# A change to a kernel

A Trainium2 kernel in Tile. Each change is traced through the code before it is run; then its result is given, and at the end why.

## The inputs

From the reference program:

~~~python
D_MODEL = 1024
BATCH = 1
SEQ = 512
DEPTH = 1
CHUNK = 64
Q_BLOCK = 128
N_MEM = 256
HEAD_DIM = 64
A_HEADS = 4
A_QK_DIM = HEAD_DIM
A_V_DIM = 2 * HEAD_DIM
B_HEADS = 8
B_DIM = HEAD_DIM
B_LEFT_CHUNKS = 8
B_BAND = B_LEFT_CHUNKS + 1
REL_CLIP = 128
C_HEADS = 4
C_DIM = 128
D_FF = 2816
ROPE_THETA = 10000.0
EPS = 1e-6
NEG = -1e30
N_BRANCH = 3
A_Q = A_HEADS * 2 * A_QK_DIM
A_V = A_HEADS * A_V_DIM
B_W = B_HEADS * B_DIM
C_W = C_HEADS * C_DIM
BRANCH_W = 512
IN_COLS = 2 * A_Q + A_V + 3 * B_W + C_W
kernel_name = "hybrid_streaming_diff_chunk_mem_layer"
_first_inputs = setup_inputs
_narrow_inputs = setup_inputs
~~~

The reference program's inputs, by name, type and shape:

~~~text
x: float32 [1, 512, 1024]
mem: float32 [1, 256, 1024]
ffn1_norm: float32 [1, 1024]
ffn1_wg: float32 [1, 1024, 2816]
ffn1_wu: float32 [1, 1024, 2816]
ffn1_wd: float32 [1, 2816, 1024]
mix_norm: float32 [1, 1024]
w_in: float32 [1, 1024, 3584]
a_q_norm: float32 [1, 64]
a_k_norm: float32 [1, 64]
a_lambda: float32 [1, 4, 64]
a_sub_norm: float32 [1, 128]
b_q_norm: float32 [1, 64]
b_k_norm: float32 [1, 64]
b_rel_bias: float32 [1, 8, 257]
mem_norm: float32 [1, 1024]
w_mem_kv: float32 [1, 1024, 1024]
c_q_norm: float32 [1, 128]
c_k_norm: float32 [1, 128]
w_gate: float32 [1, 1024, 3072]
b_gate: float32 [1, 3072]
w_branch: float32 [1, 3, 512, 1024]
w_out: float32 [1, 1024, 1024]
ffn2_norm: float32 [1, 1024]
ffn2_wg: float32 [1, 1024, 2816]
ffn2_wu: float32 [1, 1024, 2816]
ffn2_wd: float32 [1, 2816, 1024]
final_norm: float32 [1, 1024]
~~~

## The kernel

This version passes the check below. Parts that the changes do not touch are left out, as marked.

~~~python
import math
from contextlib import ExitStack
import numpy as np
import concourse.bass as bass
import concourse.tile as tile
from concourse import mybir
from concourse.masks import make_identity
from concourse._compat import with_exitstack
F32 = mybir.dt.float32
F32R = mybir.dt.float32r
AF = mybir.ActivationFunctionType
ALU = mybir.AluOpType
AX = mybir.AxisListType
PSUM = bass.MemoryType.PSUM
P = 128
D = 1024
S = 512
NT = S // P
ND = D // P
DFF = 2816
NF = DFF // P
NM = 256
NMT = NM // P
EPS = 1e-6
NEG = -1e30
AHEAD = 600
PLAN_C0 = "p2 c.qt p2 c.sc p2 f4 c.sc2 p3 f2 c.qt f2 c.pt f4 c.pv"
PLAN_C = "c.sc f1 p2 u.ot c.ot p2 u.pt c.sc2 p2 u.qt p3 c.qt f1 u.sc f1 c.pt f1 u.pv f1 c.pv"
PLAN_A = "c.sc p2 c.ot c.sc2 p3 u.pt p2 u.qt u.ot p2 c.pt f2 u.sc f1 u.pv c.pv f3"
PLAN_B = "p5 u.pt p2 u.qt u.ot p2 f1 u.sc f1 u.pv f4"
PLAN_END = "p2 u.ot p1 u.pt p1 u.qt f1 u.sc f1 u.pv"
WARM = 32
CHUNKS = (4, 6, 6, 6)
HS = S // 2
LAMBDA_INIT = 0.8 - 0.6 * math.exp(-0.3 * 0)
C_SCALE = 128 ** -0.5
@with_exitstack
def layer_kernel(ctx: ExitStack, tc: tile.TileContext, a: dict, out: bass.AP):
    nc = tc.nc
    base = ctx.enter_context(tc.tile_pool(name="base", bufs=1))
    pp = ctx.enter_context(tc.tile_pool(name="pp", bufs=1, space=PSUM, reuse_waits="tile"))
    BANKS = {"s": 2, "g": 2, "p": 1, "o": 1, "t": 2}
    def f32(ap):
        return ap.bitcast(F32)
    def bank(tag):
        return pp.tile([P, 512], F32, tag=tag, name="ps_" + tag, bufs=BANKS[tag])
    turn = [0]
    def pair():
        tags = (("s", "s"), ("g", "g"), ("p", "o"))[turn[0] % 3]
        turn[0] += 1
        return [bank(t) for t in tags]
    def buf4k(name):
        return base.tile([P, 1024], F32, tag="raw", name=name, bufs=6)
    def split(raw, hi, lo, engine=None):
        nc.scalar.copy(out=hi, in_=raw)
        (engine or nc.vector).tensor_tensor(out=lo, in0=raw, in1=f32(hi), op=ALU.subtract)
    norm_pool = [None]
    def scratch(name):
        if isinstance(norm_pool[0], list):
            parts = norm_pool[0]
            parts.append(parts.pop(0))
            return parts[-1]
        pool, tag, bufs = norm_pool[0]
        return pool.tile([P, 1024], F32, tag=tag, name=name, bufs=bufs)
    def load(src, n):
        raw = buf4k("wraw")[:, :n]
        dst = raw
        if len(src.shape) == 3:
            dst = raw.rearrange("p (a b) -> p a b", a=src.shape[1])
        nc.sync.dma_start(out=dst, in_=src)
        return raw
    def weight(src, n, pool=None, tags=("whi", "wlo"), bufs=4, raw=None, engine=None):
        if raw is None:
            raw = load(src, n)
        hi, lo = ((pool or base).tile([P, 1024], F32R, tag=t, name=t, bufs=bufs)[:, :n] for t in tags)
        split(raw, hi, lo, engine)
        return hi, lo
    def mm3(ps, st, mv, first, last):
        nc.tensor.matmul(ps, lhsT=st[0], rhs=mv[0], start=first, stop=False)
        nc.tensor.matmul(ps, lhsT=st[0], rhs=mv[1], start=False, stop=False)
        return nc.tensor.matmul(ps, lhsT=st[1], rhs=mv[0], start=False, stop=last)
    def tiny(name, n=8, bufs=4):
        return base.tile([P, 8], F32, tag="y_" + name, name=name, bufs=bufs)[:, :n]
    def rsqrt(ms, who=""):
        n = ms.shape[-1]
        rs = tiny("rs" + who, n)
        nc.gpsimd.tensor_tensor(out=rs, in0=ms, in1=mhalf[:, :n], op=ALU.pow)
        return rs
    def rsqrt_mean(ss, n, inv, who):
        ms = tiny("ms" + who, n)
        nc.vector.tensor_scalar(out=ms, in0=ss, scalar1=inv, scalar2=EPS, op0=ALU.mult, op1=ALU.add)
        return rsqrt(ms, who)
    def load_gain(name):
        g = scratch("gain")
        nc.sync.dma_start(out=g, in_=a[name].partition_broadcast(P))
        return g[:, :512], g[:, 512:]
    def square_half(src, dump, ss):
        nc.scalar.activation(out=dump, in_=src, func=AF.Square, scale=1.0 / 32.0, accum_out=ss)
    def norm_half(xn, src, rs, gain, dh):
        d = slice(dh * 512, dh * 512 + 512)
        nc.vector.scalar_tensor_tensor(out=xn[:, d], in0=src[:, d], scalar=rs, in1=gain[dh],
                                       op0=ALU.mult, op1=ALU.mult)
    def transpose_half(xn, hh, hl, t, dh):
        ps = bank("t")
        for k in range(4):
            c = (dh * 4 + k) * P
            nc.tensor.transpose(ps[:, k * P:(k + 1) * P], xn[:, c:c + P], ident)
        cols = slice(t * P, (t + 1) * P)
        split(ps.rearrange("p (k t) -> p k t", k=4), hh[:, dh * 4:dh * 4 + 4, cols], hl[:, dh * 4:dh * 4 + 4, cols])
    def norm_T(src, ss, gain, h, t):
        ms = tiny("ms", 1)
        nc.vector.tensor_scalar(out=ms, in0=ss[:, 0:1], scalar1=EPS, scalar2=ss[:, 1:2], op0=ALU.add, op1=ALU.add)
        rs = rsqrt(ms)
        xn = scratch("xn")
        for dh in range(2):
            norm_half(xn, src, rs, gain, dh)
            transpose_half(xn, h[0], h[1], t, dh)
    def right_pool(name):
        return tc.tile_pool(name=name, bufs=1, side="right", reuse_waits="tile")
    def new_M(pool):
        mh, ml = (pool.tile([P, 7, 4, HS], F32R, name=n) for n in ("mhi", "mlo"))
        return {i: (mh[:, i - 1], ml[:, i - 1]) for i in range(1, 8)}
    quarters = [0]
    def quarter():
        quarters[0] += 1
        return base.tile([P, 1024], F32, tag=("w4", "kx")[quarters[0] % 2], name="quarter", bufs=2)
    def k4(ap):
        return ap.rearrange("p (k t) -> p k t", k=4)
    class Operands:
        def __init__(self, M, raw):
            self.M, self.raw = M, raw
        def rows(self, src, ss, gain, t):
            ms = tiny("ms", 1)
            nc.vector.tensor_scalar(out=ms, in0=ss[:, 0:1], scalar1=EPS, scalar2=ss[:, 1:2], op0=ALU.add, op1=ALU.add)
            rs = rsqrt(ms)
            xn = scratch("xn")
            for dh in range(2):
                norm_half(xn, src, rs, gain, dh)
                ps = bank("t")
                for k in range(4):
                    c = (dh * 4 + k) * P
                    nc.tensor.transpose(ps[:, k * P:(k + 1) * P], xn[:, c:c + P], ident)
                nc.scalar.copy(out=self.raw[dh][:, :, t * P:(t + 1) * P], in_=k4(ps))
            self.combine(t)
        def combine(self, t):
            M, (r0, r1) = self.M, self.raw
            sub = nc.vector.tensor_tensor
            cols, first = slice(t * P, (t + 1) * P), slice(t % 2 * P, (t % 2 + 1) * P)
            def part(i, raw, c):
                split(raw, M[i][0][:, :, c], M[i][1][:, :, c])
            if t < 2:
                part(1, r0[:, :, cols], cols)
                part(2, r1[:, :, cols], cols)
                return
            if t == 2:
                self.t1, self.t2 = k4(quarter()), k4(quarter())
            t1, t2 = self.t1, self.t2
            sub(out=t1[:, :, first], in0=r0[:, :, cols], in1=r0[:, :, first], op=ALU.subtract)
            sub(out=t2[:, :, first], in0=r1[:, :, cols], in1=t1[:, :, first], op=ALU.subtract)
            part(6, t2[:, :, first], first)
            if t == 3:
                lo, hi = slice(0, HS), slice(HS, S)
                split(t1, *M[5])
                t3, t4 = k4(quarter()), k4(quarter())
                sub(out=t3, in0=r1[:, :, hi], in1=r0[:, :, hi], op=ALU.subtract)
                split(t3, *M[7])
                sub(out=t4, in0=r1[:, :, lo], in1=t2, op=ALU.subtract)
                split(t4, *M[4])
                split(r1[:, :, hi], *M[3])
    def squares(src):
        ss = tiny("ss", 2)
        dump = scratch("sq")
        for dh in range(2):
            d = slice(dh * 512, dh * 512 + 512)
            square_half(src[:, d], dump[:, d], ss[:, dh:dh + 1])
        return ss
    Mp = right_pool("M1")
    M1 = new_M(Mp.__enter__())
    memp = tc.tile_pool(name="memp", bufs=1, reuse_waits="tile")
    norm_pool[0] = (memp.__enter__(), "norm", 3)
    x_dram = nc.dram_tensor("x_mid", (S, D), F32, kind="Internal").ap()
    x_sb = base.tile([P, NT, D], F32, tag="xy", name="x_sb")
    x_v = a["x"].rearrange("(t p) d -> p t d", p=P)
    w1_raw = []
    for t in range(NT):
        nc.sync.dma_start(out=x_sb[:, t, :], in_=x_v[:, t, :])
        if t == 0:
            gain1 = load_gain("ffn1_norm")
        elif t < 3:
            w1_raw.append(load(a["ffn1_w1"][0, t - 1], 1024))
    ident = base.tile([P, P], F32, name="ident")
    make_identity(nc, ident)
    identr = base.tile([P, P], F32R, name="identr")
    nc.vector.tensor_copy(out=identr, in_=ident)
    mhalf = base.tile([P, 8], F32, name="mhalf")
    nc.vector.memset(mhalf, -0.5)
    warm = bank("s")
    for _ in range(WARM):
        nc.tensor.transpose(warm[:, 0:P], ident, ident)
    def add_rows(x_sb, acc, t, dh, scale, after=None, after_half=None, sss={}):
        d = slice(dh * 512, dh * 512 + 512)
        nc.vector.scalar_tensor_tensor(out=x_sb[:, t, d], in0=acc, scalar=scale, in1=x_sb[:, t, d],
                                       op0=ALU.mult, op1=ALU.add)
        if after:
            if dh == 0:
                sss[t] = tiny("sst", 2)
            square_half(x_sb[:, t, d], acc, sss[t][:, dh:dh + 1])
            if dh == 1:
                after(t, sss[t])
            elif after_half:
                after_half(t)
    def add_product(x_sb, stat, nk, w, scale, after, rest_tags):
        chunks = [(k, 2) for k in range(0, nk, 2)]
        ntail = 3
        for dh in range(2):
            d = slice(dh * 512, dh * 512 + 512)
            acc = pair() + pair()
            def chunk(c, *where):
                k0, n = c
                src = w[k0 * P:(k0 + n) * P, d].rearrange("(k p) d -> p k d", p=P)
                return weight(src, n * 512, *where)
            def mms(t, c, wc):
                k0, n = c
                for k in range(n):
                    mm3(acc[t], stat(k0 + k, t), (wc[0][:, k * 512:k * 512 + 512], wc[1][:, k * 512:k * 512 + 512]),
                        k0 + k == 0, k0 + k == nk - 1)
# ... lines 227 to 232 left out
            for t in range(NT):
                for c, wc in rest:
                    mms(t, c, wc)
                add_rows(x_sb, acc[t], t, dh, scale, after)
    class Job:
        def __init__(self, prep, run, blocks=1):
            self.prep, self.run, self.blocks = prep, run, blocks
    def run_jobs(jobs, ring):
        made = alive = 0
        for n, job in enumerate(jobs):
            while made < len(jobs) and (made <= n or alive + jobs[made].blocks <= ring):
                alive += jobs[made].blocks
                jobs[made].got = jobs[made].prep() if jobs[made].prep else None
                made += 1
            with tc.manual_schedule(engines={mybir.EngineType.PE}):
                job.run(job.got)
            alive -= job.blocks
    def ffn(pre, x_sb, M, fp, after, raws=None, before_last=None, after_half=None):
        w1 = a[pre + "_w1"]
        wd = a[pre + "_wd"]
        RING = 6
        spot = [0]
        def block(raw):
            spot[0] += 1
            if spot[0] % RING < 4:
                return weight(None, 1024, raw=raw)
            return weight(None, 1024, fp, ("fhi", "flo"), RING - 4, raw=raw)
        def mm7(ps, blk, m, first):
            for j in range(2):
                c = slice(j * HS, (j + 1) * HS)
                for k in range(4):
                    o = slice((j * 4 + k) * P, (j * 4 + k + 1) * P)
                    st, mv = tuple(w[:, o] for w in blk), tuple(v[:, k, :] for v in M[m])
                    for n, (x, y) in enumerate(((st[0], mv[0]), (st[0], mv[1]), (st[1], mv[0]))):
                        nc.tensor.matmul(ps[:, c], lhsT=x, rhs=y, start=first and j + k + n == 0,
                                         stop=k == 3 and n == 2, skip_group_check=True)
        class Item:
            def __init__(self, ft, G, g0, raws):
                self.ft, self.G, self.g0 = ft, G, g0
                self.raws = list(raws or [])
                self.pr = [None, None]
            def raw(self, i):
                while len(self.raws) <= i:
                    n = len(self.raws)
                    self.raws.append(load(w1[self.ft + n // 2, n % 2], 1024))
                return self.raws[i]
            def prep(self, p):
                add = nc.vector.tensor_tensor
                if p == 1:
                    return block(self.raw(0))
                if p == 2:
                    return block(self.raw(1))
                if p == 6:
                    self.s1, self.s2 = quarter(), quarter()
                    add(out=self.s1, in0=self.raw(2), in1=self.raw(3), op=ALU.add)
                    add(out=self.s2, in0=self.s1, in1=self.raw(0), op=ALU.subtract)
                    return block(self.s2)
                if p == 5:
                    got = block(self.s1)
                    self.s4 = quarter()
                    add(out=self.s4, in0=self.raw(1), in1=self.s2, op=ALU.subtract)
                    return got
                if p == 7:
                    s3 = quarter()
                    add(out=s3, in0=self.raw(0), in1=self.raw(2), op=ALU.subtract)
                    return block(s3)
                if p == 4:
                    return block(self.raw(3))
                return block(self.s4)
            def snap(self):
                v = fp.tile([P, 512], F32, tag="snap", name="snap", bufs=3)
                nc.scalar.copy(out=v, in_=self.y)
                return v
            def plus(self, ps, v):
                c = fp.tile([P, 512], F32, tag="cc", name="cc", bufs=3)
                nc.vector.tensor_tensor(out=c, in0=ps, in1=v, op=ALU.add)
                return c
            def gated(self, c, f, th):
                if self.pr[f] is None:
                    self.pr[f] = fp.tile([P, S], F32, tag="pr", name="pr", bufs=3)
                    self.n = 0
                sg = fp.tile([P, HS], F32, tag="sg", name="sg", bufs=2)
                nc.scalar.activation(out=sg, in_=c[:, :HS], func=AF.Silu)
                pr, cols = self.pr[f], slice(th * HS, (th + 1) * HS)
                nc.vector.tensor_tensor(out=pr[:, cols], in0=sg, in1=c[:, HS:], op=ALU.mult)
            def done(self, f):
                split(self.pr[f], *(v[:, self.g0 + f, :] for v in self.G))
            def run(self, p, blk):
                if p == 1:
                    self.y = bank("s")
                    mm7(self.y, blk, 1, True)
                    self.p1 = self.snap()
                elif p == 2:
                    x = bank("g")
                    mm7(x, blk, 2, True)
                    self.gated(self.plus(x, self.p1), 0, 0)
                elif p == 6:
                    mm7(self.y, blk, 6, False)
                    self.u2 = self.snap()
                elif p == 5:
                    self.z = bank("p" if self.ft // 2 % 2 else "o")
                    mm7(self.z, blk, 5, True)
                elif p == 7:
                    mm7(self.y, blk, 7, False)
                    self.u3 = self.snap()
                    self.gated(self.plus(self.z, self.u3), 1, 1)
                elif p == 4:
                    mm7(self.y, blk, 4, False)
                    self.gated(self.y, 1, 0)
                    self.done(1)
                else:
                    mm7(self.z, blk, 3, False)
                    self.gated(self.plus(self.z, self.u2), 0, 1)
                    self.done(0)
        def product(item, p):
            return Job(lambda: item.prep(p), lambda blk: item.run(p, blk))
        ft = 0
        for n, nf in enumerate(CHUNKS):
            last = n == len(CHUNKS) - 1
            G = [fp.tile([P, 6, S], F32R, tag=t, name=t) for t in ("gh", "gl")]
            items = [Item(ft + i, G, i, raws if ft + i == 0 else None) for i in range(0, nf, 2)]
            w = wd[ft * P:(ft + nf) * P, :]
            order = []
            if ft == 0:
                order += [(items[0], 1), (items[0], 2), (items[1], 1), (items[1], 2)]
            else:
                order += [(items[0], 1), (items[0], 2)]
            for i, item in enumerate(items):
                order += [(item, 6), (item, 5), (item, 7)]
                if i + 1 < len(items) and not (ft == 0 and i == 0):
                    order += [(items[i + 1], 1)]
                if ft == 0 and i == 0:
                    order += [(item, 4), (item, 3)]
                elif i + 1 < len(items):
                    order += [(item, 4), (item, 3), (items[i + 1], 2)]
            jobs = [product(*o) for o in order]
            end = [product(items[-1], 4), product(items[-1], 3)]
            z, other = ("p", "o") if (ft + nf) // 2 % 2 == 0 else ("o", "p")
            for dh in range(2):
                d = slice(dh * 512, dh * 512 + 512)
                acc = []
                def chunk(k, d=d):
                    return weight_block(w[k * P:(k + 2) * P, d].rearrange("(k p) d -> p k d", p=P))
                def weight_block(src):
                    return block(load(src, 1024))
                def mms(t, k0, wc, acc, G=G, nf=nf):
                    for k in range(k0, k0 + 2):
                        o = slice((k - k0) * 512, (k - k0) * 512 + 512)
                        mm3(acc[t], tuple(g[:, k, t * P:(t + 1) * P] for g in G), (wc[0][:, o], wc[1][:, o]),
                            k == 0, k == nf - 1)
                def banks(acc, dh=dh, z=z, other=other):
                    acc.extend(bank(t) for t in (("g", "g", "s", other) if dh == 0 else ("s", z, "g", "g")))
                if dh == 0 or not last:
                    def run(wc, k, acc=acc, mms=mms, banks=banks, nf=nf, dh=dh, last=last):
                        if k == 0:
                            banks(acc)
                        for t in range(NT):
                            mms(t, k, wc, acc)
                            if k == nf - 2:
                                add_rows(x_sb, acc[t], t, dh, 0.5, after if last else None, after_half)
                    for k in range(0, nf, 2):
                        jobs.append(Job(lambda k=k, chunk=chunk: chunk(k), lambda wc, k=k, run=run: run(wc, k)))
                        if dh == 0 and k == 0:
                            jobs += end
                else:
# ... lines 398 to 403 left out
                    for t in range(NT):
                        for i, wc in enumerate(ws):
                            mms(t, 2 * i, wc, acc)
                        add_rows(x_sb, acc[t], t, dh, 0.5, after)
            run_jobs(jobs, RING)
            ft += nf
    def new_G_as_raw(fp):
        return [fp.tile([P, 6, S], F32R, tag=t, name=t).bitcast(F32)[:, 0:4, :] for t in ("gh", "gl")]
    fpool = tc.tile_pool(name="ffn1", bufs=1, reuse_waits="tile")
# ... lines 413 to 417 left out
    def mem_rows():
# ... lines 419 to 421 left out
        mix_in["h"] = tuple(p.tile([P, ND, S], F32R, name=n) for n in ("hh", "hl"))
        mix_in["mTp"] = right_pool("mTp")
        p = mix_in["mTp"].__enter__()
        mix_in["mT"] = [p.tile([P, ND, NM], F32R, name=n) for n in ("mh", "ml")]
        gain = load_gain("mem_norm")
        for t in range(NMT):
            mt = scratch("mt")
            nc.sync.dma_start(out=mt, in_=a["mem"][t * P:(t + 1) * P, :])
            norm_T(mt, squares(mt), gain, mix_in["mT"], t)
    def row_mix(t, ss):
        if t == 0:
            mix_in["g"] = load_gain("mix_norm")
        norm_T(x_sb[:, t, :], ss, mix_in["g"], mix_in["h"], t)
        nc.sync.dma_start(out=x_dram[t * P:(t + 1) * P, :], in_=x_sb[:, t, :])
    ffn("ffn1", x_sb, M1, fp, row_mix, raws=w1_raw, before_last=mem_rows)
    h2, mT = mix_in["h"], mix_in["mT"]
    fpool.__exit__(None, None, None)
    memp.__exit__(None, None, None)
    memp = tc.tile_pool(name="memw", bufs=1, reuse_waits="tile")
    mem_pool = memp.__enter__()
    def heads(ap, n):
        return ap.rearrange("p (h d) -> p h d", h=n)
    def rows_product(acc, actT, w, c0, **where):
        for c in range(4):
            wc = weight(w[c * 256:(c + 1) * 256, c0:c0 + 512].rearrange("(k p) n -> p k n", p=P), 1024, **where)
            for t, ps in enumerate(acc):
                for j in range(2):
                    k, o = 2 * c + j, slice(j * 512, j * 512 + 512)
                    mm3(ps, tuple(m[:, k, t * P:(t + 1) * P] for m in actT), (wc[0][:, o], wc[1][:, o]),
                        k == 0, k == ND - 1)
        return acc
    def head_norm(src, dst, sq):
        nh, hd = src.shape[1], src.shape[2]
        nc.scalar.activation(out=sq, in_=src, func=AF.Square)
        ss = tiny("hss", nh)
        nc.vector.tensor_reduce(out=ss, in_=sq, axis=AX.X, op=ALU.add)
        rs = rsqrt_mean(ss, nh, 1.0 / hd, "h")
        nc.vector.tensor_tensor(out=dst, in0=src, in1=rs.unsqueeze(2).broadcast_to([P, nh, hd]), op=ALU.mult)
    def norm4(ps, yn, sq, gain):
        head_norm(heads(ps, 4), heads(yn, 4), heads(sq, 4))
        v = heads(yn, 4)
        nc.vector.tensor_tensor(out=v, in0=v, in1=gain.unsqueeze(1).broadcast_to([P, 4, 128]), op=ALU.mult)
        return yn
    def heads_T(yn, dst, cols):
        ps = bank("t")
        for h in range(4):
            nc.tensor.transpose(ps[:, h * P:(h + 1) * P], yn[:, h * P:(h + 1) * P], ident)
        split(heads(ps, 4), dst[0][:, :, cols], dst[1][:, :, cols])
    mem_w = dict(pool=mem_pool, tags=("mwh", "mwl"), bufs=2)
    gck, gcq = (mem_pool.tile([P, P], F32, name="gc" + n) for n in "kq")
    for g, n in ((gck, "k"), (gcq, "q")):
        nc.sync.dma_start(out=g, in_=a[f"c_{n}_norm"].partition_broadcast(P))
    mkT = [base.tile([P, 4, NM], F32R, tag="w4", name=n, bufs=2) for n in ("mkh", "mkl")]
    mk_ps = rows_product([bank("s") for _ in range(NMT)], mT, a["w_mem_kv"], 0, **mem_w)
    for t in range(NMT):
        yn = mem_pool.tile([P, 512], F32, tag="mk", name="mk", bufs=3)
        sq = mem_pool.tile([P, 512], F32, tag="mk", name="mksq", bufs=3)
        heads_T(norm4(mk_ps[t], yn, sq, gck), mkT, slice(t * P, (t + 1) * P))
    cq_ps = rows_product([bank(t) for t in ("p", "g", "g", "o")], h2, a["w_in"], 3072)
    y_sb = base.tile([P, ND, S], F32, tag="xy", name="y_sb")
    c_rows = y_sb[:, ND - NT:, :]
    for t in range(NT):
        sq = mem_pool.tile([P, 512], F32, tag="mk", name="cqsq", bufs=3)
        norm4(cq_ps[t], c_rows[:, t, :], sq, gcq)
    lam = mem_pool.tile([P, 512], F32, tag="mk", name="lam", bufs=3)
    la = lam[:, 0:256].rearrange("p (u v d) -> p u v d", u=2, v=2)
    nc.sync.dma_start(out=la, in_=a["a_lambda"].rearrange("(u v) d -> u v d", u=2).partition_broadcast(P))
    lp = heads(lam[:, 256:384], 2)
    nc.vector.tensor_tensor(out=lp, in0=la[:, :, 0, :], in1=la[:, :, 1, :], op=ALU.mult)
    le = base.tile([P, 4], F32, name="le")
    nc.vector.tensor_reduce(out=le[:, 0:2], in_=lp, axis=AX.X, op=ALU.add)
    nc.scalar.activation(out=le[:, 0:2], in_=le[:, 0:2], func=AF.Exp)
    nlam = le[:, 2:3]
    nc.vector.tensor_scalar(out=nlam, in0=le[:, 1:2], scalar1=-LAMBDA_INIT, scalar2=le[:, 0:1],
                            op0=ALU.add, op1=ALU.subtract)
    mv_ps = rows_product([bank("s") for _ in range(NMT)], mT, a["w_mem_kv"], 512, **mem_w)
    mv = base.tile([P, NMT, 512], F32, tag="kx", name="mv", bufs=2)
# ... lines 499 to 503 left out
    mix_o = tc.tile_pool(name="mixo", bufs=1, reuse_waits="tile")
    mo = mix_o.__enter__()
    mix = tc.tile_pool(name="mix", bufs=1, reuse_waits="tile")
    mp = mix.__enter__()
    def bcast(name, src, n):
        g = mp.tile([P, n], F32, name=name)
        nc.sync.dma_start(out=g, in_=src.partition_broadcast(P))
        return g
    gsub = bcast("gsub", a["a_sub_norm"], 128)
    nc.vector.tensor_scalar(out=gsub, in0=gsub, scalar1=1.0 - LAMBDA_INIT, scalar2=None, op0=ALU.mult)
    gb = mp.tile([P, 2, 64], F32, name="gb")
    ga = mp.tile([P, 2, 64], F32, name="ga")
    for g, pre in ((ga, "a"), (gb, "b")):
        nc.sync.dma_start(out=g[:, 0, :], in_=a[pre + "_q_norm"].partition_broadcast(P))
        nc.sync.dma_start(out=g[:, 1, :], in_=a[pre + "_k_norm"].partition_broadcast(P))
        nc.vector.tensor_scalar(out=g[:, 0, :], in0=g[:, 0, :], scalar1=0.125, scalar2=None, op0=ALU.mult)
    cg = mp.tile([P, NT, 2, 64], F32, name="cg")
    sg = mp.tile([P, NT, 2, 64], F32, name="sg")
    rope = a["rope"].rearrange("(t p) c j -> p t c j", p=P)
    for c in range(2):
        nc.sync.dma_start(out=cg[:, :, c, :], in_=rope[:, :, 0, :])
        nc.sync.dma_start(out=sg[:, :, c, :], in_=rope[:, :, 1, :])
        nc.gpsimd.tensor_tensor(out=cg[:, :, c, :], in0=cg[:, :, c, :],
                                in1=ga[:, c, :].unsqueeze(1).broadcast_to([P, NT, 64]), op=ALU.mult)
        for hf in range(2):
            o, i = slice(hf * 32, hf * 32 + 32), slice(32 - hf * 32, 64 - hf * 32)
            nc.gpsimd.tensor_tensor(out=sg[:, :, c, o], in0=sg[:, :, c, o],
                                    in1=ga[:, c, i].unsqueeze(1).broadcast_to([P, NT, 32]), op=ALU.mult)
    hb = mp.tile([P, 24], F32, name="hb")
    with nc.allow_non_contiguous_dma(reason="3072 words, once"):
        nc.sync.dma_start(out=hb, in_=a["b_gate"].rearrange("(n p) -> p n", p=P))
    nc.vector.tensor_scalar(out=hb, in0=hb, scalar1=0.5, scalar2=None, op0=ALU.mult)
    def p_tile(name):
        return mp.tile([P, 512], F32, tag="p", name=name, bufs=4)
    def pT_tile(name):
        return mp.tile([P, 512], F32, tag="pT", name=name, bufs=2)
    def proj_rows(ps, chunks, t, n):
        cols = slice(t * P, (t + 1) * P)
        for k in range(ND):
            w = chunks[k // 2]
            o = slice((k % 2) * n, (k % 2) * n + n)
            mm3(ps[:, :n], (h2[0][:, k, cols], h2[1][:, k, cols]), (w[0][:, o], w[1][:, o]), k == 0, k == ND - 1)
            yield
    def new_oT(name):
        return (mo.tile([P, 4, S], F32R, tag="oh", name=name + "h", bufs=2),
                mo.tile([P, 4, S], F32R, tag="ol", name=name + "l", bufs=2))
    def p_transposed(pt, n):
        ps = bank("t")
        for j in range(n):
            nc.tensor.transpose(ps[:, j * P:(j + 1) * P], pt[:, j * P:(j + 1) * P], ident)
        pT = pT_tile("pT")
        nc.scalar.copy(out=pT[:, :n * P], in_=ps[:, :n * P])
        return pT
    class MemStep:
        def __init__(self, i):
            self.i = i
            self.qs = slice(i * P, (i + 1) * P)
        def qt(self):
            self.cq = [mp.tile([P, 4, P], F32R, tag="gt", name=n, bufs=2) for n in ("cqh", "cql")]
            heads_T(c_rows[:, self.i, :], self.cq, slice(0, P))
        def sc(self):
            self.sum = tiny("csum", 4)
            self.pts = []
            self.scores(0)
        def sc2(self):
            self.scores(1)
        def scores(self, hp):
# ... lines 571 to 576 left out
            nc.vector.tensor_reduce(out=nm, in_=sv, axis=AX.X, op=ALU.max, negate=True)
            nc.vector.tensor_scalar(out=nm, in0=nm, scalar1=C_SCALE, scalar2=None, op0=ALU.mult)
            pt = p_tile("p")
            for j in range(2):
                h = 2 * hp + j
                nc.scalar.activation(out=heads(pt, 2)[:, j, :], in_=sv[:, j, :], func=AF.Exp, scale=C_SCALE,
                                     bias=nm[:, j:j + 1], accum_out=self.sum[:, h:h + 1])
            self.pts.append(pt)
        def pt(self):
            self.pT = [p_transposed(pt, 4) for pt in self.pts]
        def pv(self):
            self.o = bank("s")
            for hp, pT in enumerate(self.pT):
                for j in range(4):
                    h, m = 2 * hp + j // NMT, j % NMT
                    hs = slice(h * P, (h + 1) * P)
                    nc.tensor.matmul(self.o[:, hs], lhsT=pT[:, j * P:(j + 1) * P], rhs=mv[:, m, hs],
                                     start=m == 0, stop=m == NMT - 1)
            nc.vector.reciprocal(out=self.sum, in_=self.sum)
            self.ot_sb = c_rows[:, self.i, :]
            nc.vector.tensor_tensor(out=heads(self.ot_sb, 4), in0=heads(self.o, 4),
                                    in1=self.sum.unsqueeze(2).broadcast_to([P, 4, P]), op=ALU.mult)
        def ot(self):
            ps = bank("t")
            for h in range(4):
                nc.tensor.transpose(ps[:, h * P:(h + 1) * P], self.ot_sb[:, h * P:(h + 1) * P], ident)
            split(heads(ps, 4), oc[0][:, :, self.qs], oc[1][:, :, self.qs])
    class Unit:
        def __init__(self, u):
            self.u, self.isa = u, u < 4
            self.ws = None
        def start(self):
            self.ws = [weight(a["w_u"][self.u, c], 768) for c in range(4)]
            self.qk = mo.tile([P, 4, S], F32R, tag="qk", name="qk", bufs=2)
            self.kx = base.tile([P, 2, S], F32R, tag="kx", name="kx", bufs=2)
            self.v = mp.tile([P, NT, P], F32, tag="vt", name="vt", bufs=2)
            if not self.isa:
                self.wb = base.tile([P, 2, 512], F32, tag="w4", name="wb", bufs=2)
                for c in range(2):
                    nc.sync.dma_start(out=self.wb[:, c, :], in_=a["relb"][(self.u - 4) * 2 + c])
                nc.gpsimd.memset(self.wb[0:64, :, 448:512], NEG)
    class UnitStep:
        def __init__(self, unit, i):
            self.un, self.i = unit, i
            self.qs = slice(i * P, (i + 1) * P)
        def proj(self):
# ... lines 623 to 627 left out
            with tc.high_priority(offset=AHEAD):
                x = heads(ps[:, 0:256], 4)
                sq = mp.tile([P, 4, 64], F32, tag="squ", name="squ", bufs=2)
                nc.scalar.activation(out=sq, in_=x, func=AF.Square)
                nc.scalar.copy(out=un.v[:, t, :], in_=ps[:, 256:384])
                ss = tiny("hss", 4)
                nc.vector.tensor_reduce(out=ss, in_=sq, axis=AX.X, op=ALU.add)
                rs = rsqrt_mean(ss, 4, 1.0 / 64, "h")
                y2 = mp.tile([P, 4, 64], F32, tag="y2", name="y2", bufs=2)
                xq, y2q = (v.rearrange("p (g c) d -> p g c d", g=2) for v in (x, y2))
                def rep(tab):
                    return tab.unsqueeze(2).broadcast_to([P, 2, 2, tab.shape[-1]])
                if un.isa:
                    yb = mp.tile([P, 4, 64], F32, tag="yb", name="yb", bufs=2)
                    ybq = yb.rearrange("p (g c) d -> p g c d", g=2)
                    for hf in range(2):
                        o, i = slice(hf * 32, hf * 32 + 32), slice(32 - hf * 32, 64 - hf * 32)
                        nc.vector.tensor_tensor(out=ybq[:, :, :, o], in0=xq[:, :, :, i], in1=rep(sg[:, t, :, o]),
                                                op=ALU.mult)
                    nc.vector.tensor_tensor(out=y2q, in0=xq, in1=rep(cg[:, t, :, :]), op=ALU.mult)
                    nc.vector.tensor_tensor(out=y2, in0=y2, in1=yb, op=ALU.add)
                else:
                    nc.vector.tensor_tensor(out=y2q, in0=xq, in1=rep(gb), op=ALU.mult)
                nc.vector.tensor_tensor(out=y2, in0=y2, in1=rs.unsqueeze(2).broadcast_to([P, 4, 64]), op=ALU.mult)
                hl = mp.tile([P, 4, 3, 64], F32R, tag="hl3", name="hl3", bufs=2)
                nc.scalar.copy(out=hl[:, :, 0, :], in_=y2)
                nc.vector.tensor_tensor(out=hl[:, :, 1, :], in0=y2, in1=f32(hl[:, :, 0, :]), op=ALU.subtract)
                nc.scalar.copy(out=hl[:, 2:4, 2, :], in_=y2[:, 2:4, :])
            self.hl = hl
        def qt(self):
            un, hl, qs = self.un, self.hl, self.qs
            p1 = bank("t")
            for c in range(4):
                nc.tensor.transpose(p1[:, c * P:(c + 1) * P].bitcast(F32R),
                                    hl[:, c, 0:2, :].rearrange("p a b -> p (a b)"), identr)
            nc.scalar.copy(out=un.qk[:, :, qs], in_=heads(p1, 4))
            p2 = bank("t")
            for c in range(2):
                nc.tensor.transpose(p2[:, c * P:(c + 1) * P].bitcast(F32R),
                                    hl[:, 2 + c, 1:3, :].rearrange("p a b -> p (a b)"), identr)
            nc.vector.tensor_copy(out=un.kx[:, :, qs], in_=heads(p2[:, 0:256], 2))
        def sc(self):
# ... lines 670 to 673 left out
            for c in range(2):
                s_ps = bank("s")
                q = un.qk[:, c, qs]
                for j, k in enumerate((un.qk[:, 2 + c, :nk], un.kx[:, c, :nk])):
                    out_ = s_ps[:, :nk]
                    if i == 0:
                        k, out_ = k.unsqueeze(1).broadcast_to([P, 2, P]), heads(s_ps[:, :256], 2)
                    nc.tensor.matmul(out_, lhsT=q, rhs=k, start=j == 0, stop=j == 1)
                pt = p_tile("p")[:, :nk]
                self.pts.append(pt)
                nm = tiny("nm", 1)
                src = s_ps[:, :nk]
                if un.isa:
                    nc.vector.memset(s_ps[0:64, nk - 64:nk], NEG)
                else:
                    nc.vector.tensor_tensor(out=pt, in0=src, in1=un.wb[:, c, 512 - nk:512], op=ALU.add)
                    src = pt
                nc.vector.tensor_reduce(out=nm, in_=src, axis=AX.X, op=ALU.max, negate=True)
                nc.scalar.activation(out=pt, in_=src, func=AF.Exp, bias=nm, accum_out=self.sum[:, c:c + 1])
            self.rr = tiny("rr", 2)
            nc.vector.reciprocal(out=self.rr, in_=self.sum)
            if un.isa:
                cf = tiny("cf", 1)
                nc.vector.tensor_scalar(out=cf, in0=self.rr[:, 1:2], scalar1=self.sum[:, 0:1], scalar2=nlam,
                                        op0=ALU.mult, op1=ALU.mult)
                p0, p1 = self.pts
                nc.vector.scalar_tensor_tensor(out=p0, in0=p1, scalar=cf, in1=p0, op0=ALU.mult, op1=ALU.add)
                self.pts = [p0]
        def pt(self):
            self.pT = [p_transposed(pt, self.i + 1) for pt in self.pts]
        def pv(self):
            un, i = self.un, self.i
            self.o = o = bank("o")
            for c, pT in enumerate(self.pT):
                vs = slice(0, 128) if un.isa else slice(c * 64, c * 64 + 64)
                for j in range(i + 1):
                    nc.tensor.matmul(o[:, vs], lhsT=pT[:, j * P:(j + 1) * P], rhs=un.v[:, j, vs],
                                     start=j == 0, stop=j == i)
            self.ot_sb = ot = mp.tile([P, P], F32, tag="ot", name="ot", bufs=3)
            o, rr = o[:, 0:P], self.rr
            if un.isa:
                ss = tiny("oss", 1)
                nc.scalar.activation(out=ot, in_=o, func=AF.Square, scale=rr[:, 0:1], accum_out=ss)
                rs = rsqrt_mean(ss, 1, 1.0 / P, "o")
                nc.vector.tensor_tensor(out=rs, in0=rs, in1=rr[:, 0:1], op=ALU.mult)
                nc.vector.scalar_tensor_tensor(out=ot, in0=o, scalar=rs, in1=gsub, op0=ALU.mult, op1=ALU.mult)
            else:
                nc.vector.tensor_tensor(out=heads(ot, 2), in0=heads(o, 2),
                                        in1=rr.unsqueeze(2).broadcast_to([P, 2, 64]), op=ALU.mult)
        def ot(self):
            un = self.un
            ps = self.o[:, P:2 * P]
            nc.tensor.transpose(ps, self.ot_sb, ident)
            split(ps, *(v[:, un.u % 4, self.qs] for v in oTs[un.u // 4]))
    def weight_blocks(src):
        for c in range(src.shape[0]):
            raw = load(src[c], 768)
            hi = mp.tile([P, 768], F32R, tag="fh", name="fh", bufs=2)
            lo = mp.tile([P, 768], F32R, tag="fl", name="fl", bufs=2)
            split(raw, hi, lo)
            for j in range(6):
                yield hi[:, j * P:(j + 1) * P], lo[:, j * P:(j + 1) * P]
    def gate(n, d, ws, dst):
        ps = bank("g")
        for k in range(ND):
            mm3(ps, next(ws), (h2[0][:, k, :], h2[1][:, k, :]), k == 0, k == ND - 1)
            if k == ND - 1:
                nc.scalar.activation(out=dst, in_=ps, func=AF.Tanh, scale=0.5, bias=hb[:, n * ND + d:n * ND + d + 1])
            yield
    def branch(d, ws, oT, g, first, done):
        ps = bank("g")
        for k in range(4):
            mm3(ps, next(ws), tuple(v[:, k, :] for v in oT), k == 0, k == 3)
            if k == 3:
                y = y_sb[:, d, :]
                nc.vector.scalar_tensor_tensor(out=g, in0=g, scalar=1.0, in1=ps, op0=ALU.add, op1=ALU.mult)
                if not first:
                    nc.gpsimd.tensor_tensor(out=y, in0=y, in1=g, op=ALU.add)
                if done:
                    done(d)
            yield
    def gates_first(n):
        ws = weight_blocks(a["w_gf"])
        for d in range(ND):
            yield from gate(n, d, ws, y_sb[:, d, :])
        for d in range(ND):
            yield from branch(d, ws, oc, y_sb[:, d, :], True, None)
    def gate_pieces(n, done=None):
        ws = weight_blocks(a["w_gb"][n])
        for d0 in range(0, ND, 2):
            gts = [mp.tile([P, S], F32, tag="gt", name="gt", bufs=2) for _ in range(2)]
            for j, gt in enumerate(gts):
                yield from gate(n, d0 + j, ws, gt)
            for j, gt in enumerate(gts):
                yield from branch(d0 + j, ws, oTs[n], gt, False, done)
    def advance(gen, n):
        for _ in range(n):
            next(gen, None)
# ... lines 772 to 776 left out
    def due(kind, stage):
        most = 1 if stage == "qt" and kind == "c" else NT
        steps = todo[kind, stage][:most]
        del todo[kind, stage][:most]
        for st in steps:
            with tc.high_priority(offset=AHEAD):
                getattr(st, stage)()
            if stage in nxt[kind]:
                todo[kind, nxt[kind][stage]].append(st)
    def born(kind, step):
        todo[kind, "qt"].append(step)
    def run(step, plan):
        work = {"p": step.proj() if step else fill, "f": fill}
        for item in plan.split():
            if "." in item:
                due(*item.split("."))
            else:
                advance(work[item[0]], int(item[1:]))
        if step:
            born("u", step)
    yT = []
    def y_done(d):
        if d == 0:
            yT.append(new_oT("y"))
        if d == 4:
            yT.append([mo.tile([P, 4, S], F32R, tag="qk", name=n, bufs=2) for n in ("yh", "yl")])
        yh, yl = (v[:, d % 4, :] for v in yT[d // 4])
        nc.scalar.mul(out=yh, in_=y_sb[:, d, :], mul=0.5)
        nc.vector.scalar_tensor_tensor(out=yl, in0=y_sb[:, d, :], scalar=0.5, in1=f32(yh),
                                       op0=ALU.mult, op1=ALU.subtract)
    def fillers():
        yield from gates_first(2)
        yield from gate_pieces(0)
        yield from gate_pieces(1, y_done)
    with tc.manual_schedule(engines={mybir.EngineType.PE}):
# ... lines 812 to 814 left out
        for u in range(8):
            un = Unit(u)
            for i in range(NT):
                if u in (0, 4) and i == 2:
                    oTs.append(new_oT("o" + "ab"[u // 4]))
                run(UnitStep(un, i), (PLAN_C0 if i == 0 else PLAN_C) if u == 0 else PLAN_A if u < 4 else PLAN_B)
        for _ in range(3):
# ... lines 822 to 830 left out
    ops = Operands(M2, [rp.tile([P, 4, S], F32, name=n) for n in ("raw0", "raw1")])
    x_sb = base.tile([P, NT, D], F32, tag="xy", name="x_sb")
# ... lines 833 to 835 left out
    def row_ffn(t, ss):
        if t == 0:
            parts = [mo.tile([P, NT, 512], F32, tag=tag, name="norms", bufs=2) for tag in ("oh", "ol")]
            parts = [v.rearrange("p a b -> p (a b)")[:, o:o + 1024] for v in parts for o in (0, 1024)]
            norm_pool[0] = parts[:1]
            ffn_in["g"] = load_gain("ffn2_norm")
            norm_pool[0] = parts[1:]
        ops.rows(x_sb[:, t, :], ss, ffn_in["g"], t)
# ... lines 844 to 848 left out
    fpool = tc.tile_pool(name="ffn2", bufs=1, reuse_waits="tile")
    fp = fpool.__enter__()
    gf = []
    def row_half(t):
        if t == 0:
            gf.extend(load_gain("final_norm"))
        v = x_sb[:, t, :512]
        nc.gpsimd.tensor_tensor(out=v, in0=v, in1=gf[0], op=ALU.mult)
    def row_out(t, ss):
        ms = tiny("ms", 1)
        nc.vector.tensor_scalar(out=ms, in0=ss[:, 0:1], scalar1=EPS, scalar2=ss[:, 1:2], op0=ALU.add, op1=ALU.add)
        rs = rsqrt(ms)
        xn = scratch("xn")
        nc.scalar.mul(out=xn[:, :512], in_=x_sb[:, t, :512], mul=rs)
        nc.sync.dma_start(out=out[t * P:(t + 1) * P, :512], in_=xn[:, :512])
        norm_half(xn, x_sb[:, t, :], rs, gf, 1)
        nc.scalar.dma_start(out=out[t * P:(t + 1) * P, 512:], in_=xn[:, 512:])
# ... lines 866 to 868 left out
def _rope_table():
    half = 32
    inv = np.float32(10000.0) ** (-np.arange(half, dtype=np.float32) / np.float32(half))
    ang = np.arange(S, dtype=np.float32)[:, None] * inv.astype(np.float32)[None, :]
    c, s = np.cos(ang).astype(np.float32), np.sin(ang).astype(np.float32)
    return np.ascontiguousarray(np.stack([np.concatenate([c, c], 1), np.concatenate([-s, s], 1)], 1))
# ... lines 875 to 899 left out
def kernel(**inputs):
# ... lines 901 to 904 left out
    for name, v in _layout(inputs).items():
        arrays[f"in_{name}"] = v
        aps[name] = nc.dram_tensor(f"in_{name}", v.shape, mybir.dt.from_np(v.dtype), kind="ExternalInput").ap()
    out = nc.dram_tensor("out", (S, D), F32, kind="ExternalOutput").ap()
# ... lines 909 to 913 left out
~~~

## The check

Each version is built for the chip and then run in the instruction-level simulator with its race detector on. The run must end, and the outputs must be finite and agree with the reference within bounds. A version can fail by a data race, a semaphore race, a deadlock, NaN or inf, wrong values, a read of memory that it has not written, or a refusal by the build. The simulator fills memory that was never written with NaN and refuses most reads of bytes that still belong to an earlier tile. Tile gives a tile its slot at its first write; tiles of one tag take their slots in the order in which the code first writes them, while other ready work may be reordered; a deadlock over slots is found when the kernel is built.

## Change 1, to the kernel above

~~~diff
--- before.py
+++ after.py
@@ -144,7 +144,7 @@
             self.combine(t)
         def combine(self, t):
             M, (r0, r1) = self.M, self.raw
-            sub = nc.vector.tensor_tensor
+            sub, neg = nc.vector.tensor_tensor, nc.vector.scalar_tensor_tensor
             cols, first = slice(t * P, (t + 1) * P), slice(t % 2 * P, (t % 2 + 1) * P)
             def part(i, raw, c):
                 split(raw, M[i][0][:, :, c], M[i][1][:, :, c])
@@ -155,8 +155,9 @@
             if t == 2:
                 self.t1, self.t2 = k4(quarter()), k4(quarter())
             t1, t2 = self.t1, self.t2
-            sub(out=t1[:, :, first], in0=r0[:, :, cols], in1=r0[:, :, first], op=ALU.subtract)
-            sub(out=t2[:, :, first], in0=r1[:, :, cols], in1=t1[:, :, first], op=ALU.subtract)
+            sub(out=t1[:, :, first], in0=r0[:, :, first], in1=r0[:, :, cols], op=ALU.subtract)
+            neg(out=t2[:, :, first], in0=r1[:, :, cols], scalar=-1.0, in1=t1[:, :, first], op0=ALU.mult,
+                op1=ALU.subtract)
             part(6, t2[:, :, first], first)
             if t == 3:
                 lo, hi = slice(0, HS), slice(HS, S)
@@ -164,7 +165,7 @@
                 t3, t4 = k4(quarter()), k4(quarter())
                 sub(out=t3, in0=r1[:, :, hi], in1=r0[:, :, hi], op=ALU.subtract)
                 split(t3, *M[7])
-                sub(out=t4, in0=r1[:, :, lo], in1=t2, op=ALU.subtract)
+                neg(out=t4, in0=r1[:, :, lo], scalar=-1.0, in1=t2, op0=ALU.mult, op1=ALU.subtract)
                 split(t4, *M[4])
                 split(r1[:, :, hi], *M[3])
     def squares(src):
@@ -269,36 +270,38 @@
         class Item:
             def __init__(self, ft, G, g0, raws):
                 self.ft, self.G, self.g0 = ft, G, g0
-                self.raws = list(raws or [])
+                self.raws = dict(enumerate(raws or []))
                 self.pr = [None, None]
+            def quadrant(self, i):
+                return w1[self.ft + i // 2, i % 2]
             def raw(self, i):
-                while len(self.raws) <= i:
-                    n = len(self.raws)
-                    self.raws.append(load(w1[self.ft + n // 2, n % 2], 1024))
+                if i not in self.raws:
+                    self.raws[i] = load(self.quadrant(i), 1024)
                 return self.raws[i]
+            def total(self, i, j):
+                v = quarter()
+                nc.sync.dma_start(out=v, in_=self.quadrant(i))
+                nc.gpsimd.dma_start(out=v, in_=self.quadrant(j), accum_op=ALU.add)
+                return v
             def prep(self, p):
-                add = nc.vector.tensor_tensor
                 if p == 1:
+                    self.s1 = self.total(2, 3)
                     return block(self.raw(0))
                 if p == 2:
+                    self.s3 = self.total(2, 0)
                     return block(self.raw(1))
+                if p == 5:
+                    return block(self.s1)
                 if p == 6:
-                    self.s1, self.s2 = quarter(), quarter()
-                    add(out=self.s1, in0=self.raw(2), in1=self.raw(3), op=ALU.add)
-                    add(out=self.s2, in0=self.s1, in1=self.raw(0), op=ALU.subtract)
-                    return block(self.s2)
-                if p == 5:
+                    nc.vector.tensor_tensor(out=self.s1, in0=self.s1, in1=self.raw(0), op=ALU.add)
                     got = block(self.s1)
-                    self.s4 = quarter()
-                    add(out=self.s4, in0=self.raw(1), in1=self.s2, op=ALU.subtract)
+                    nc.gpsimd.dma_start(out=self.s1, in_=self.quadrant(1), accum_op=ALU.add)
                     return got
                 if p == 7:
-                    s3 = quarter()
-                    add(out=s3, in0=self.raw(0), in1=self.raw(2), op=ALU.subtract)
-                    return block(s3)
+                    return block(self.s3)
                 if p == 4:
                     return block(self.raw(3))
-                return block(self.s4)
+                return block(self.s1)
             def snap(self):
                 v = fp.tile([P, 512], F32, tag="snap", name="snap", bufs=3)
                 nc.scalar.copy(out=v, in_=self.y)
@@ -307,14 +310,15 @@
                 c = fp.tile([P, 512], F32, tag="cc", name="cc", bufs=3)
                 nc.vector.tensor_tensor(out=c, in0=ps, in1=v, op=ALU.add)
                 return c
-            def gated(self, c, f, th):
+            def gated(self, c, f, th, sign=1.0):
                 if self.pr[f] is None:
                     self.pr[f] = fp.tile([P, S], F32, tag="pr", name="pr", bufs=3)
                     self.n = 0
                 sg = fp.tile([P, HS], F32, tag="sg", name="sg", bufs=2)
-                nc.scalar.activation(out=sg, in_=c[:, :HS], func=AF.Silu)
+                nc.scalar.activation(out=sg, in_=c[:, :HS], func=AF.Silu, scale=sign)
                 pr, cols = self.pr[f], slice(th * HS, (th + 1) * HS)
-                nc.vector.tensor_tensor(out=pr[:, cols], in0=sg, in1=c[:, HS:], op=ALU.mult)
+                nc.vector.scalar_tensor_tensor(out=pr[:, cols], in0=c[:, HS:], scalar=sign, in1=sg, op0=ALU.mult,
+                                               op1=ALU.mult)
             def done(self, f):
                 split(self.pr[f], *(v[:, self.g0 + f, :] for v in self.G))
             def run(self, p, blk):
@@ -335,10 +339,10 @@
                 elif p == 7:
                     mm7(self.y, blk, 7, False)
                     self.u3 = self.snap()
-                    self.gated(self.plus(self.z, self.u3), 1, 1)
+                    self.gated(self.plus(self.z, self.u3), 1, 1, -1.0)
                 elif p == 4:
                     mm7(self.y, blk, 4, False)
-                    self.gated(self.y, 1, 0)
+                    self.gated(self.y, 1, 0, -1.0)
                     self.done(1)
                 else:
                     mm7(self.z, blk, 3, False)
@@ -358,7 +362,7 @@
             else:
                 order += [(items[0], 1), (items[0], 2)]
             for i, item in enumerate(items):
-                order += [(item, 6), (item, 5), (item, 7)]
+                order += [(item, 5), (item, 6), (item, 7)]
                 if i + 1 < len(items) and not (ft == 0 and i == 0):
                     order += [(items[i + 1], 1)]
                 if ft == 0 and i == 0:
~~~

### Trace

**Step 1. Hunks in order.**
- `combine` head: `neg` is bound to `nc.vector.scalar_tensor_tensor`.
- `combine`, t >= 2: `t1` has its operands swapped and `t2` becomes `-r1 - t1`; both are `quarter()` tiles.
- `combine`, t == 3: `t4` becomes `-r1lo - t2`.
- `Item.__init__`, `quadrant`, `raw`, `total`: `raws` becomes a dict, and `total` fills a `quarter()` by a sync DMA and then an accumulating gpsimd DMA.
- `prep`: `s1` is made at p 1 and `s3` at p 2. `s1` is changed in place at p 6, and p 3 reads it again. Tags `w4`, `kx` and `raw` are touched.
- `gated` gains `sign`, and its product becomes a `scalar_tensor_tensor`.
- `run`: p 7 and p 4 pass `-1.0`.
- Order: 5 now comes before 6, which touches the z bank (`p`/`o`) and the y bank (`s`).

**Step 2. The algebra: do the flipped signs agree without a change to the weights?**
Name the weight quadrants A11, A12, A21, A22 for `raw` 0 to 3. Name `r0` low and high B11 and B12, and `r1` low and high B21 and B22.
- New operands: t1 = B11-B12, t2 = -B22-B11+B12, t3 = B22-B12, t4 = -B21+B22+B11-B12.
- New weights: s1 = A21+A22; after p 6, s1 = A11+A21+A22; s3 = A21+A11; after the last accumulate, s1 = A11+A12+A21+A22.

u2 = A11·B11 + (A11+A21+A22)·t2 = A11B12 - A11B22 - A21B11 + A21B12 - A21B22 - A22B11 + A22B12 - A22B22.

z after p 5 is A21B11 - A21B12 + A22B11 - A22B12. Then u2 + z = A11B12 - A11B22 - A21B22 - A22B22. Product 3 adds (A11+A12+A21+A22)·B22, which leaves A11B12 + A12B22. That is the f = 0, th = 1 block with sign +1.

u3 = u2 + (A21+A11)(B22-B12) = -A21B11 - A22B11 + A22B12 - A22B22. Adding z of p 5 gives -A21B12 - A22B22, minus the f = 1, th = 1 block. Adding A22·t4 gives -A21B11 - A22B21, minus the f = 1, th = 0 block. Both get `-1.0`. Products 1 and 2 still give f = 0, th = 0. The identities hold with unsigned weights, so the left-out `_layout` need not change.

**Step 3. `gated` with a sign.** Is silu(c)·c restored?
`scale=sign` gives Silu(-c) on the negated half, and `scalar=sign` negates `c[:, HS:]` before the product with `sg`. For p 4, `c` is `self.y` in PSUM and `sg` is in SBUF, so the Vector instruction has one PSUM input. Shapes are [128,256] on each side.

**Step 4. `neg` in `combine`.** In0 is [128,4,128], in1 is [128,4,128], and the scalar is an immediate; at t == 3 all are [128,4,256]. `t1` columns 0:128 are written at t = 2 and 128:256 at t = 3, before `split(t1, *M[5])` and before `t4` reads `t2`. All operands are SBUF.

**Step 5. Reads before writes of `s1`, `s3` and `raws`.** Does every order reach p 1 and p 2 first?
First chunk, two items, order: (0,1) (0,2) (1,1) (1,2) (0,5) (0,6) (0,7) (0,4) (0,3) (1,5) (1,6) (1,7), then chunk k = 0, then (1,4) (1,3). Preps follow job order in `run_jobs`.
A middle chunk: (0,1) (0,2) (0,5) (0,6) (0,7) (1,1) (0,4) (0,3) (1,2) (1,5) and so on; the last item's 4 and 3 come in `end`.
So 5 always reads S1, 6 makes the three-term sum, and 3 reads the four-term sum. `raw(0)` at p 6 was loaded at p 1. `w1_raw` gives keys 0 and 1, and key 3 loads at p 4. `quadrant(i)` gives the old index pairs.

**Step 6. Quarter slots: can the longer lives of `s1` deadlock?**
There are two tags with two slots each, taken alternately. `combine` takes four, then each item takes `s1` and then `s3`, so all `s1` share one tag and all `s3` the other.
- First chunk: s1_0, s3_0, s1_1, s3_1 fill four slots. s1_2 comes in the next `run_jobs`, after (0,3).
- Middle: s1_{i+1} is taken before prep 3 of item i, so two live, and s1_{i+2} follows prep 3 of item i. s3_{i+1} follows prep 7 of item i.

Each `s1` and `s3` tile needs only a slot whose last reader is earlier in the code. Eleven items take 22, so parity stays even for ffn2. No cycle arises here.

**Step 7. `raw` slots (6) and the block ring.** In the first chunk the loads are raw0, raw1, r0_1, r1_1, r3_0. `raw(0)` of item 1 is last read at (1,6), and the sixth load is a `wd` chunk after it. In a middle chunk r0_{i+1} outlives only r3_i and r1_{i+1}. Each prep still returns one block, so `spot` keeps four base slots and two `fp` slots.

**Step 8. Ordering of the accumulating DMAs.** In `total`, a sync DMA writes `v` and a gpsimd DMA then adds to the same bytes. The Trainium skill's DMA page warns that an accumulate reads its destination and writes it later, so the earlier DMA's semaphore must be awaited. Both name the tile `v` as `out`, so the tracked write-after-write dependency gives that wait.
At p 6 the in-place add follows the Scalar and Vector reads in `block(self.s1)` of p 5. The later `dma_start(out=self.s1, ... accum_op=ALU.add)` follows the p 6 split as write after read, and the split at p 3 follows the DMA's write. Each partition is named once, so no element repeats within a DMA.
On the gpsimd queue, this DMA waits on splits, which wait for ring slots freed by earlier PE jobs, so no later instruction is needed.

**Step 9. Legality.** The same skill page ties accumulate to GpSimd; both sides are declared or loaded as F32 rows of 1024 and SBUF is the destination. The gpsimd DMAs are the first in the printed code. Does descriptor scratch exist?
The SBUF page reserves 16 KiB per partition of 224. In ffn1: base is raw 24, whi/wlo 32, w4 8, kx 8, xy 16, small about 3, so 91 KiB. M1 is 56, norm 12, and `fp` is 24 + 16 + 6 + 6 + 6 + 2 = 60. The sum is about 219 KiB, above 208. The unchanged pools fit in the passing version, so the reservation there appears smaller than 16 KiB. What the left-out part of `kernel` sets cannot be read. The skill's 1 MiB example takes 9 + 9 descriptors of 16 bytes per engine, which is small. This stays open as a risk, with no printed line making it a failure. SBUF tags and sizes do not grow.

**Step 10. PSUM after the swap.** `self.z` opens with its own `start` in `p` or `o`, and y stays in `s`. For ft = 4 the first z is `o`; the chunk before has z = `p` and other = `o`, and its dh = 0 accumulators were evacuated before. `snap` order (p1, u2, u3) is unchanged, since p 5 takes none.

**Step 11. Weighing.** The signs cancel exactly, every first write precedes its reads, and slots and banks rotate without a cycle. The riskiest new access is the accumulate into `s1` at p 6, closed by the tile dependency on `out=self.s1` after `got = block(self.s1)`. The remaining doubt is the build's treatment of SWDGE scratch in so full an SBUF, which would come first as a refusal. The forecast is a pass.

Verdict before the run: it passes the check (chance of passing: 70 in 100).

### Result

The version passed the check. It also gave the right result on a Trainium2 chip.

## Why change 1 passed

A near version deadlocked:

~~~text
DeadlockException: Deadlock detected!
Tile quarter_283 (needed by I-284, InstTensorTensor from kernel.py::295) is waiting for a slot of tag 'kx' of pool 'base' (bufs=2); all of that tag's slots are held by quarter_251, quarter_265.
Tile quarter_936 (needed by I-937, InstDMACopy from kernel.py::283) is waiting for a slot of tag 'w4' of pool 'base' (bufs=2); all of that tag's slots are held by quarter_274, quarter_436.
Tile wraw_930 (needed by I-931, InstDMACopy from kernel.py::70) is waiting for a slot of tag 'raw' of pool 'base' (bufs=6); all of that tag's slots are held by wraw_543, wraw_581, wraw_654, wraw_688, wraw_729, wraw_74.
[cut]
~~~

From that version to this one:

~~~diff
--- before.py
+++ after.py
@@ -291,17 +291,16 @@
                     self.s3 = self.total(2, 0)
                     return block(self.raw(1))
-                if p == 6:
-                    self.s2 = quarter()
-                    nc.vector.tensor_tensor(out=self.s2, in0=self.s1, in1=self.raw(0), op=ALU.add)
-                    got = block(self.s2)
-                    nc.gpsimd.dma_start(out=self.s2, in_=self.quadrant(1), accum_op=ALU.add)
-                    return got
                 if p == 5:
                     return block(self.s1)
+                if p == 6:
+                    nc.vector.tensor_tensor(out=self.s1, in0=self.s1, in1=self.raw(0), op=ALU.add)
+                    got = block(self.s1)
+                    nc.gpsimd.dma_start(out=self.s1, in_=self.quadrant(1), accum_op=ALU.add)
+                    return got
                 if p == 7:
                     return block(self.s3)
                 if p == 4:
                     return block(self.raw(3))
-                return block(self.s2)
+                return block(self.s1)
             def snap(self):
                 v = fp.tile([P, 512], F32, tag="snap", name="snap", bufs=3)
@@ -364,5 +363,5 @@
                 order += [(items[0], 1), (items[0], 2)]
             for i, item in enumerate(items):
-                order += [(item, 6), (item, 5), (item, 7)]
+                order += [(item, 5), (item, 6), (item, 7)]
                 if i + 1 < len(items) and not (ft == 0 and i == 0):
                     order += [(items[i + 1], 1)]
~~~

The riskiest place is the supply of `quarter()` slots: two tags, `kx` and `w4`, with `bufs=2` each, taken alternately.

The first chunk preps (item 0, p 1), (item 0, p 2), (item 1, p 1), (item 1, p 2). That creates `s1`, `s3`, `s1`, `s3`, so both `s1` tiles share one tag and both slots of it are full.

The near version then ran p 6 with `self.s2 = quarter()`, a fifth tile, which alternation puts on the `s1` tag. Its add reads `in0=self.s1`, so item 0's `s1` cannot be released before that add runs. Item 1's `s1` is last read at its own p 5, whose block takes an `fhi`/`flo` slot after the block of item 0's p 6, and that block waits for this same add. Item 1's own `s2` would be the sixth tile and falls on the other tag. The message fits: `quarter_283`, needed by an InstTensorTensor, waits for `kx`, held by `quarter_251` and `quarter_265`, likely those two `s1` tiles. The waits for `w4` and `raw` are likely consequences.

The rule, from the message and the stated slot rule: a tile's first writer must not read a tile that holds the slot it waits for, when the other slot is freed only by work that waits behind that writer.

Here `nc.vector.tensor_tensor(out=self.s1, in0=self.s1, in1=self.raw(0), op=ALU.add)` takes no new slot. It overwrites the sum that p 5 needs, so `order += [(item, 5), (item, 6), (item, 7)]` is what keeps it right.

The trace in hindsight. The forecast was right. Step 6 decided it: four quarter tiles fill four slots, and every later `s1` or `s3` waits only on readers earlier in the code. Step 5 supplied the other half, that p 5 reads `s1` before p 6 changes it.



The recount agrees: 11 items take 22 quarters, and the four block identities hold.

Step 9's doubt over SWDGE scratch at about 219 KiB is settled for this build, which accepted the accumulating DMAs; the chip run also gave the right result. The size of the scratch reservation stays unprinted, and its smaller value there was an inference. Step 2's remark on `_layout` rested on left-out lines, and the result agrees with it.

To carry over. When intermediate sums are given longer lives in a two-slot rotating tag, list for each new tile which tiles hold its tag and whether its own first writer reads one of them. Where a sum is updated in place to save the slot, check that every reader of the old value comes earlier in the job order.
